# A change to a kernel

A Trainium2 kernel in raw Bass for eight cores. Each change is traced through the code before it is run; then its result is given, and at the end why.

## The inputs

From the reference program:

~~~python
D_MODEL = 1024
BATCH = 8
SEQ = 2048
DEPTH = 4
DEC_BATCH = 128
DEC_SEQ = 8
PAST_LEN = 16384
PAGE_SIZE = 128
POOL_WINDOWS = (2, 4, 8, 16)
N_POOL_GROUPS = len(POOL_WINDOWS)
POOL_GROUP_DIM = D_MODEL // 8
WIDTH_A = N_POOL_GROUPS * POOL_GROUP_DIM
POOL_BUF = max(POOL_WINDOWS) - 1
CHUNK = 128
N_SGU_HEADS = 8
SGU_HEAD_DIM = D_MODEL // N_SGU_HEADS
WIDTH_B = N_SGU_HEADS * SGU_HEAD_DIM
D_FF = 4 * D_MODEL
D_IN = WIDTH_A + 2 * WIDTH_B + 2 * D_MODEL
EPS = 1e-6
kernel_name = "pool_sgu_gated_hybrid_step"
def setup_inputs(seed: int = 0) -> dict:
    key = jax.random.key(seed)
    ks = jax.random.split(key, 24)
    f32 = jnp.float32
    def nrm(k, shape, scale):
        return jax.random.normal(k, shape, f32) * scale
    return {
        "x_prompt": nrm(ks[0], (BATCH, SEQ, D_MODEL), 1.0),
        "x_sample": nrm(ks[1], (DEC_BATCH, DEC_SEQ, D_MODEL), 1.0),
        "state_pool": nrm(ks[2], (DEPTH, DEC_BATCH, POOL_BUF, WIDTH_A), 1.0),
        "w_in": nrm(ks[3], (DEPTH, D_MODEL, D_IN), D_MODEL ** -0.5),
        "w_pool_grp": nrm(ks[4], (DEPTH, N_POOL_GROUPS, POOL_GROUP_DIM, POOL_GROUP_DIM), POOL_GROUP_DIM ** -0.5),
        "pool_scale": 1.0 + nrm(ks[5], (DEPTH, WIDTH_A), 0.1),
        "w_spatial": nrm(ks[6], (DEPTH, N_SGU_HEADS, CHUNK, CHUNK), 0.1),
        "b_spatial": 1.0 + nrm(ks[7], (DEPTH, N_SGU_HEADS, CHUNK), 0.1),
        "ln_v_g": 1.0 + nrm(ks[8], (DEPTH, WIDTH_B), 0.05),
        "ln_v_b": nrm(ks[9], (DEPTH, WIDTH_B), 0.02),
        "w_branch_a": nrm(ks[10], (DEPTH, WIDTH_A, D_MODEL), WIDTH_A ** -0.5),
        "w_branch_b": nrm(ks[11], (DEPTH, WIDTH_B, D_MODEL), WIDTH_B ** -0.5),
        "w_out": nrm(ks[12], (DEPTH, D_MODEL, D_MODEL), D_MODEL ** -0.5),
        "w_up": nrm(ks[13], (DEPTH, D_MODEL, D_FF), D_MODEL ** -0.5),
        "w_down": nrm(ks[14], (DEPTH, D_FF, D_MODEL), D_FF ** -0.5),
        "g_pre_mix": 1.0 + nrm(ks[15], (DEPTH, D_MODEL), 0.05),
        "g_post_mix": 1.0 + nrm(ks[16], (DEPTH, D_MODEL), 0.05),
        "g_pre_ffn": 1.0 + nrm(ks[17], (DEPTH, D_MODEL), 0.05),
        "g_post_ffn": 1.0 + nrm(ks[18], (DEPTH, D_MODEL), 0.05),
    }
~~~

## The kernel

This version passes the check below. Parts that the changes do not touch are left out, as marked.

~~~python
import numpy as np
from contextlib import ExitStack
import concourse.bass as bass
import concourse.mybir as mybir
from concourse.bass_utils import run_bass_kernel_spmd
F32 = mybir.dt.float32
BF16 = mybir.dt.bfloat16
AF = mybir.ActivationFunctionType
ALU = mybir.AluOpType
D = 1024
DEPTH = 4
NCORES = 8
SEQ = 2048
EPS = 1e-6
TMAX = 768
BLOCKS = [(0, 768, False), (768, 768, False), (1536, 512, True)]
NSLAB = 30
NSLOT = 8
AW = 896
NX = 9
ENGINES = ("pe", "act", "dve", "pool", "sp")
SL_A, SL_U, SL_V, SL_BA, SL_GA, SL_GB, SL_WO, SL_UP, SL_DN = 0, 1, 3, 5, 6, 8, 12, 14, 22
B11, B21, B12, B22 = 0, 2, 4, 6
DN_ORDER = [SL_DN + q for q in range(8)]
DN_SAMPLES = [SL_DN + q for q in (4, 5, 6, 7, 0, 1, 2, 3)]
SLAB_ORDER = list(range(SL_DN)) + DN_ORDER
SAMPLES_ORDER = list(range(SL_DN)) + DN_SAMPLES
EARLY_ORDER = [SL_V, SL_A, SL_U, SL_U + 1, SL_V + 1] + list(range(SL_BA, SL_DN)) + DN_SAMPLES
FIRST_ORDER = [0, 1, 2, 3, 4, 6, 5] + list(range(7, SL_DN)) + DN_ORDER
WHOLE = 8
SEEDED = (4, 5, 6, 7)
class Layer:
    def __init__(self, L):
        self.L, self.bi, self.l = L, L // DEPTH, L % DEPTH
        p0, npr, samp = BLOCKS[self.bi]
        self.npr, self.samp = npr, samp
        self.T = npr + (128 if samp else 0)
        self.NT = self.T // 128
        self.NP = self.NT // 2
        self.H = 128 * self.NP
        self.SBASE = 15 + npr
        self.first, self.last = L == 0, self.l == DEPTH - 1
        self.nxt = L + 1 if L + 1 < DEPTH * len(BLOCKS) else None
        self.nsamp = self.nxt is not None and BLOCKS[self.nxt // DEPTH][2]
        self.early = samp and self.l > 0
        self.M = 3 if self.l == 0 else self.NP
        self.mix = [(0, 128 * self.M), (128 * self.M, self.T - 128 * self.M)]
        self.mt = [list(range(self.M)), list(range(self.M, self.NT))]
        self.ffn = [(0, self.H), (self.H, self.T - self.H)]
        self.ft = [list(range(self.NP)), list(range(self.NP, self.NT))]
        self.W = self.T // 2
        self.wt = list(range(-(-self.W // 128)))
        used = [self.xs(i) for i in range(self.NT)] + ([self.xs(self.NT), SPK] if samp else [])
        self.free = [k for k in range(NX) if k not in used]
    def xs(self, i):
        return (6 * self.bi + i) % NX
    def late(self, i):
        return self.l == 0 and self.bi > 0 and i > 2
    def is_s(self, i):
        return self.samp and i == self.NT - 1
    def half(self, i):
        return 0 if i < self.M else 1
SPK = (6 * 2 + 6) % NX
LAYERS = [Layer(L) for L in range(DEPTH * len(BLOCKS))]
def layer_loads(L):
    y = LAYERS[L]
    return FIRST_ORDER if L == 0 else EARLY_ORDER if y.early else SAMPLES_ORDER if y.samp else SLAB_ORDER
LOADS = [(L, s) for L in range(len(LAYERS)) for s in layer_loads(L)]
LOAD_AT = {ls: n for n, ls in enumerate(LOADS)}
def mm_us(n, N):
    return n * (N / 2400.0 + 0.0025)
def act_us(N):
    return 0.17 + N / 1200.0
def dve_us(N, rate=1):
    return 0.15 + N / 960.0 / rate
SUMMED = {"P6": "T2", "P7": "T3", "P5": "T1", "P4": "T4"}
def slab_of(w, s8):
    return {"u": SL_U, "ga": SL_GA, "gb": SL_GB, "up": SL_UP}[w] + s8 * (2 if w == "gb" else 1)
def squared(y, j):
    return [("up", y.L, j, 0), ("up", y.L, j, 1)] if j < 4 * WHOLE else [("up", y.L, j)]
class Plan:
    def __init__(self):
        self.order = {e: [] for e in ENGINES}
        self.clk = {e: 0.0 for e in ENGINES}
        self.tdma = 0.0
        self.chains = []
        self.loaded = 0
        self.free_at = {}
        self.there = {}
        self.xin = {}
        self.hst_n = 0
        self.norm = {}
        self.hst_user = {}
        self.when = {}
    def put(self, e, us, ready, *step):
        end = max(self.clk[e], ready) + us
        self.clk[e] = end - (0.08 if e == "dve" else 0.0)
        self.order[e].append(step)
        self.when[step] = end + (0.26 if e == "pe" else 0.1)
        return self.when[step]
    def dma(self, e, us, lat, *step):
        self.clk[e] += 0.55 if e == "pool" else 0.05
        self.tdma = max(self.clk[e], self.tdma) + us
        self.order[e].append(step)
        return self.tdma + lat
    def start(self, chain):
        c = [0.0, False, chain, True]
        self.chains.append(c)
        self.advance(c)
        return c
    def advance(self, c):
        try:
            c[0], c[1] = next(c[2])
        except StopIteration:
            c[3] = False
            if c in self.chains:
                self.chains.remove(c)
    def flush(self, c):
        while c is not None and c[3]:
            self.advance(c)
    def pump(self, pe=True):
        while True:
            due = [c for c in self.chains if c[0] <= self.clk["pe"] and (pe or not c[1])]
            if not due:
                return
            self.advance(min(due, key=lambda c: c[0]))
    def drain(self):
        while self.chains:
            self.advance(min(self.chains, key=lambda c: c[0]))
    def load_next(self):
        if self.loaded < len(LOADS):
            L, s = LOADS[self.loaded]
            self.there[L, s] = self.dma("pool", 5.7, 2.0, "slab", L, s)
            self.loaded += 1
    def pace(self):
        while self.loaded < len(LOADS) and self.clk["pool"] <= self.clk["pe"]:
            n = self.loaded
            if n >= NSLOT and self.free_at.get(LOADS[n - NSLOT], 1e9) > self.clk["pe"]:
                return
            self.load_next()
    def need(self, L, *slabs):
        for s in slabs:
            while (L, s) not in self.there:
                self.load_next()
    def release(self, L, *slabs):
        for s in slabs:
            self.free_at[L, s] = self.clk["pe"]
    def mm(self, us, *step, after=()):
        self.pace()
        self.pump()
        return self.put("pe", us, max([0.0] + [self.when.get(k, 0.0) for k in after]), *step)
    def normed(self, nk, L, tiles):
        return [("htc", L, nk, i) for i in tiles]
# ... lines 154 to 168 left out
    def norm_of(self, nk, L, i, ready):
        yield ready(), False
        yield from self.norm_tail(nk, L, i, ready())
    def launch(self, key, chain):
        c = [0.0, False, chain, True]
        self.norm[key] = c
        self.chains.append(c)
        self.advance(c)
    def need_norm(self, nk, L, tiles):
        for i in tiles:
            self.flush(self.norm.get((nk, L, i)))
    def mix_chain(self, y, i, r0):
        a = self.put("act", 0.8, r0, "osq", y.L, i, 0)
        d = self.put("dve", 0.69, r0, "oog", y.L, i, 1)
        a = self.put("act", 0.8, d, "osq", y.L, i, 1)
        d = self.put("dve", 0.69, a - 0.8, "oog", y.L, i, 0)
        r = self.put("pool", 1.3, a, "mrs", y.L, i)
        yield r, False
        r = self.put("dve", 1.28, r, "xum", y.L, i)
        yield r, False
        yield from self.norm_tail("f", y.L, i, r)
    def final_chain(self, y, i, ready):
        yield ready, False
        r = self.put("pool", 1.3, ready, "frs", y.L, i)
        yield r, False
        r = self.put("dve", 1.55, r, "xuf", y.L, i)
        if not y.last:
            yield r, False
            yield from self.norm_tail("m", y.L + 1, i, r)
        else:
            self.dma("sp", 1.5, 6.0, "ystore", y.L, i)
    def stage_x(self, y, i):
        self.clk["sp"] = max(self.clk["sp"], self.clk["pe"])
        self.xin[y.bi, i] = self.dma("sp", 1.5, 20.0, "xstage", y.L, i)
        self.launch(("m", y.L, i), self.norm_of("m", y.L, i, lambda: self.xin[y.bi, i]))
    def load_x(self, y, i):
        self.xin[y.bi, i] = self.dma("sp", 1.5, 6.0, "xload", y.L, i)
# ... lines 206 to 236 left out
    def evac(self, r, N, *step):
        return self.put("act", act_us(N), r, *step)
    def a_stage(self, y, n, js=range(4)):
        self.need(y.L, SL_A)
        N = y.mix[n][1]
        for j in js:
            r = self.mm(mm_us(8, N), "a", y.L, n, j, after=self.normed("m", y.L, y.mt[n]))
            self.aev = self.evac(r, N, "a", y.L, n, j)
            self.pump(False)
    def u_stage(self, y, n, halves=(0, 1)):
        N = y.mix[n][1]
        for half in halves:
            self.need(y.L, SL_U + half)
            for hh in range(4):
                r = self.mm(mm_us(8, N), "u", y.L, n, half * 4 + hh)
                self.evac(r, N, "u", y.L, n, half * 4 + hh)
                self.pump(False)
    def ln_chain(self, y, i, ready):
        yield ready, False
        r = self.put("pool", 0.9, ready, "vrs", y.L, i)
        yield r, False
        self.put("dve", 1.0 if not y.is_s(i) else 2.0, r, "ln", y.L, i)
    def v_stage(self, y, i, halves=(0, 1)):
        for half in halves:
            self.need(y.L, SL_V + half)
            r = self.mm(mm_us(8, 512), "v", y.L, i, half, after=self.normed("m", y.L, [i]))
            r = self.evac(r, 512, "v", y.L, i, half)
            r = self.put("dve", 0.69, r, "bn", y.L, i, half)
            self.pump(False)
        if 1 not in halves:
            return
        r = self.put("dve", 0.21, r, "bnag", y.L, i)
        self.lns.append(self.start(self.ln_chain(y, i, r)))
# ... lines 270 to 283 left out
    def pool_proj(self, y, n):
        N = y.mix[n][1]
        for g in (3, 2, 1, 0):
            r = self.mm(mm_us(1, N), "pp", y.L, n, g)
            self.evac(r, N, "pp", y.L, n, g)
            self.pump(False)
    def gate(self, y, w, j, n):
        N = y.mix[n][1]
        self.need(y.L, (SL_GA + j // 4) if w == "ga" else (SL_GB + 2 * (j // 4)))
        r = self.mm(mm_us(8, N), w, y.L, j, n)
        self.evac(r, N, w, y.L, j, n)
        SG_OF[w, y.L, j, n] = self.sg_n
        SG_USER[self.sg_n] = (w, y.L, j, n)
        self.sg_n += 1
        self.pump(False)
    def branch_a(self, y, j, n):
        N = y.mix[n][1]
        self.need(y.L, SL_BA)
        r = self.mm(mm_us(4, N), "ba", y.L, j, n)
        self.put("dve", dve_us(N), r, "ba", y.L, j, n)
        self.pump(False)
    def spatial(self, y, h, n):
        N = y.mix[n][1]
        self.pump()
        r = self.put("pe", mm_us(N // 128, 140), 0.0, "sp", y.L, h, n)
        self.put("dve", 2 * dve_us(N), r, "sp", y.L, h, n)
    def branch_b(self, y, j, n):
        N = y.mix[n][1]
        for k in ((0, 1, 2) if j == 0 else (j + 2,)):
            if k < 8:
                self.gate(y, "gb", k, n)
        self.need(y.L, SL_GB + 1 + 2 * (j // 4))
        r = self.mm(mm_us(8, N), "bb", y.L, j, n)
        self.put("dve", 2 * dve_us(N), r, "bb", y.L, j, n)
        self.pump(False)
        if n == 1 and j in (3, 7):
            self.release(y.L, SL_GB + 2 * (j // 4), SL_GB + 1 + 2 * (j // 4))
    def out_proj(self, y, i):
        self.need(y.L, SL_WO, SL_WO + 1)
        for part in range(4):
            self.pump()
            r = self.put("pe", mm_us(4, 512), self.when.get(("bb", y.L, (2, 5, 6, 7)[part], y.half(i)), 0.0), "out", y.L, i, part)
        self.pump(False)
        self.launch(("f", y.L, i), self.mix_chain(y, i, r))
    def up_group(self, y, j, n):
        N = y.ffn[n][1]
        self.need(y.L, SL_UP + j // 4)
        r = self.mm(mm_us(8, N), "up", y.L, j, n, after=self.normed("f", y.L, y.ft[n]))
        r = self.evac(r, N, "up", y.L, j, n)
        self.put("dve", dve_us(N, 2), r, "up", y.L, j, n)
        self.pump(False)
    def prep(self, y, phase):
        L = 0 if y is None else y.nxt
        if phase == 0:
            self.put("dve", dve_us(1024, 2), 0.0, "wmt", L)
        elif phase == 1 and LAYERS[L].samp:
            for h0 in (0, 4):
                r = self.put("pe", 0.25, 0.0, "wst", L, h0)
                self.put("dve", 0.69, r, "wst", L, h0)
        elif phase == 2:
            for h0 in (0, 4):
                r = self.put("pe", 0.25, 0.0, "cm", L, h0)
                self.put("dve", 0.69, r, "cm", L, h0)
    def layer(self, y):
        L = y.L
# ... lines 349 to 357 left out
        for n in range(2):
# ... lines 359 to 381 left out
            elif n == 1:
                for half in range(2):
                    for m in range(2):
                        self.u_stage(y, m, (half,))
            if n == 1 and not y.first:
                self.pool_proj(y, 0)
            pooled = newest
            if not y.first:
                for i in y.mt[n]:
                    self.v_stage(y, i, (1,) if y.early and y.is_s(i) else (0, 1))
# ... lines 392 to 405 left out
        for j in range(8):
# ... lines 407 to 415 left out
            if j == 0:
                for c in self.lns:
                    self.flush(c)
                if y.nxt is not None:
                    self.dma("pool", 1.5, 2.0, "par", y.nxt)
                    self.dma("pool", 0.8, 2.0, "wpg", y.nxt)
# ... lines 422 to 441 left out
        self.need_norm("f", L, y.ft[0])
        for j in range(4 * WHOLE):
            self.up_group(y, j, 0)
        self.release(L, SL_WO, SL_WO + 1)
        self.put("pe", 0.9, 0.0, "scrub", L)
        if WHOLE < 8:
            self.need_norm("f", L, y.wt)
            for s8 in (WHOLE, WHOLE + 1):
                self.open_quads(y, "up", s8)
        self.need_norm("f", L, y.ft[1])
        if WHOLE < 8:
            for what in ("T1", "T3", "T2"):
                self.put("dve", dve_us(4 * y.W, 2), 0.0, "tsum", L, "f", what)
            for what in ("S3", "S2", "S14"):
                self.slab_sum(y, "up", WHOLE, what)
        for s8 in range(WHOLE):
            for jj in range(4):
                self.up_group(y, s8 * 4 + jj, 1)
            self.release(L, SL_UP + s8)
            if y.nxt is not None and s8 < 3:
                self.prep(y, s8)
            self.a21_sum(y, s8)
        if WHOLE < 8:
            self.put("dve", dve_us(4 * y.W, 2), 0.0, "tsum", L, "f", "T4")
        for s8 in range(WHOLE, 8):
            self.quads(y, "up", s8, s8 < WHOLE + 2, s8 + 1 if s8 < 7 else None)
            self.release(L, SL_UP + s8)
            if y.nxt is not None and WHOLE <= s8 < 3:
                self.prep(y, s8)
            self.a21_sum(y, s8)
        self.drain()
        self.dma("sp", 1.5, 2.0, "g", L, "post_f")
        if y.nxt is not None:
            self.dma("sp", 1.5, 2.0, "g", y.nxt, "pre_m")
        if y.last and y.nxt is not None:
            for i in range(3):
                self.load_x(LAYERS[y.nxt], i)
        self.down(y)
    def a21_sum(self, y, s8):
        if s8 < 4:
            self.put("dve", dve_us(4 * y.H, 2), 0.0, "asum", y.L, "S3", 4 * s8)
    def slab_sum(self, y, w, s8, what):
        self.need(y.L, slab_of(w, s8))
        us = dve_us(2048 if what == "S14" else 1024, 2)
        self.put("dve", us, self.there[y.L, slab_of(w, s8)], "ssum", y.L, w, s8, what)
    def product(self, y, w, s8, name, q, *after):
        self.need(y.L, slab_of(w, s8))
        return self.mm(mm_us(4, y.W), "wp", y.L, w, s8, name, q, after=after)
    def open_quads(self, y, w, s8):
        L = y.L
        for q in range(2):
            r = self.product(y, w, s8, "P1", q, *self.normed("f", L, y.wt))
            self.put("act", act_us(y.W), r, "wc", L, w, s8, "seed", q)
        for q in range(2):
            r = self.product(y, w, s8, "P2", q, ("wc", L, w, s8, "seed", q))
            self.put("act", act_us(y.W), r, "we", L, w, s8, "C11", q)
    def second_row(self, y, w, s8, name, q, r):
        yield r, False
        r = self.put("dve", dve_us(y.W), r, "wa", y.L, w, s8, name, q)
        yield r, False
        r = self.put("act", act_us(y.W), r, "we", y.L, w, s8, name, q)
        if name == "C21":
            yield r, False
            self.put("dve", dve_us(y.T, 2), r, "sq", y.L, 4 * s8 + 2 + q)
    def first_row(self, y, w, s8, q, r):
        yield r, False
        r = self.put("act", act_us(y.W), r, "we", y.L, w, s8, "C12", q)
        yield r, False
        self.put("dve", dve_us(y.T, 2), r, "sq", y.L, 4 * s8 + q)
    def quads(self, y, w, s8, opened, following):
        L = y.L
        for name in (("P6", "P7", "P5", "P4", "P3") if opened else ("P1", "P7", "P6", "P2", "P5", "P4", "P3")):
            for q in range(2):
                after = {"P1": [], "P2": [("wc", L, w, s8, "seed", q)],
                         "P7": [("ssum", L, w, s8, "S3"), ("tsum", L, "f", "T3")],
                         "P6": [("ssum", L, w, s8, "S2"), ("tsum", L, "f", "T2"), ("wc", L, w, s8, "seed", q)],
                         "P5": [("ssum", L, w, s8, "S14"), ("wc", L, w, s8, "u2", q)],
                         "P4": [("tsum", L, "f", "T4"), ("wc", L, w, s8, "p7", q)],
                         "P3": [("wa", L, w, s8, "C22", q)]}[name]
                r = self.product(y, w, s8, name, q, *after)
                if name in ("P1", "P7", "P6"):
                    self.put("act", act_us(y.W), r, "wc", L, w, s8, {"P1": "seed", "P7": "p7", "P6": "u2"}[name], q)
                elif name == "P2":
                    self.put("act", act_us(y.W), r, "we", L, w, s8, "C11", q)
                elif name == "P5":
                    self.start(self.second_row(y, w, s8, "C22", q, r))
                elif name == "P4":
                    self.start(self.second_row(y, w, s8, "C21", q, r))
                else:
                    self.start(self.first_row(y, w, s8, q, r))
            if following is not None and name == "P6":
                for what in ("S3", "S2"):
                    self.slab_sum(y, w, following, what)
            if following is not None and name == "P3":
                self.slab_sum(y, w, following, "S14")
    def wsum(self, y, what):
        sources = {"T3": (B12, B22), "T2": (B12, B11), "T4": (B21, B11), "T1": (B11, B22)}[what]
        for q in range(2):
            self.need(y.L, *[SL_DN + w + q for w in sources])
            self.put("dve", 2.28, 0.0, "wsum", y.L, what, q)
    def prod(self, y, name, p, w):
        L = y.L
        behind = {"P2": [("seed", L, p)], "P6": [("seed", L, p)], "P5": [("u2copy", L, p)], "P3": [("c22", L, p)],
                  "P4": [("addu", L, p)]}.get(name, [])
        for q in range(2):
            self.need(L, SL_DN + w + q)
            for k0 in (0, 4):
                self.pace()
                self.pump()
                after = behind + ([("wsum", L, SUMMED[name], q)] if name in SUMMED else [])
                r = self.put("pe", mm_us(4, 512), max([0.0] + [self.when.get(k, 0.0) for k in after]),
                             "dn", L, name, p, 2 * q + k0 // 4)
        self.pump(False)
        return r
    def asums(self, y, what):
        for k in range(0, 16, 4):
            self.put("dve", dve_us(4 * y.H, 2), 0.0, "asum", y.L, what, k)
    def std_tile(self, y, half):
        for part in range(4):
            self.pace()
            self.pump()
            r = self.put("pe", mm_us(8, 512), 0.0, "std", y.L, half, part)
        self.pump(False)
        a = self.put("act", 0.8, r, "dsq", y.L, "S", half)
        self.put("dve", 0.69, a, "dog", y.L, "S", half)
    def finish(self, y, i, ready):
        if y.last:
            self.ffn[i] = self.start(self.final_chain(y, i, ready))
        else:
            self.launch(("m", y.L + 1, i), self.final_chain(y, i, ready))
    def free_w(self, y, w):
        self.release(y.L, SL_DN + w, SL_DN + w + 1)
    def down(self, y):
        L, NP = y.L, y.NP
# ... lines 576 to 646 left out
    def make(self):
        self.sg_n = 0
        self.begin()
        for y in LAYERS:
            self.layer(y)
        self.drain()
        return self.order
HST_OF, SG_OF, SG_USER = {}, {}, {}
def pool_steps(y, g, kind, c0):
    fix = y.bi == 0 and kind == "p" and c0 == 0
    return [("sum", k) for k in range(g + 1)] + ([("fix", 0)] if fix else []) + [("diff", 0)] + ([("fixdiff", 0)] if fix else [])
class Counts:
    def __init__(self):
        self.table, self.total, self.sem, self.covered = {}, {}, {}, {}
        self.dry = True
    def again(self):
        self.total, self.covered, self.dry = {}, {}, False
    def tick(self, name, inc, *key):
        self.total[name] = self.total.get(name, 0) + inc
        self.table[key] = (name, self.total[name])
        return self.sem[name], inc
    def due(self, engine, *keys):
        out = []
        if not self.dry:
            for key in keys:
                name, value = self.table[key]
                if self.covered.get((engine, name), 0) < value:
                    self.covered[engine, name] = value
                    out.append((self.sem[name], value))
        return out
class Dry:
    def then_inc(self, sem, n):
        return self
    def same(self, *a, **k):
        return self
# ... lines 682 to 684 left out
    def __init__(self):
        self.of, self.before = {}, {}
        self.again()
    def again(self):
        self.tenant, self.next, self.held = {}, 0, set()
    def take(self, freed_by, *key):
        while self.next in self.held:
            self.next = (self.next + 1) % 8
        b = self.next
        self.next = (b + 1) % 8
        return b, self.give(b, freed_by, *key)
    def give(self, b, freed_by, *key):
        before = self.tenant.get(b)
        self.tenant[b] = freed_by
        self.of[key] = b
        if before:
            self.before[key] = before
        return before
SEMAPHORES = (["matmuls", "scalar_out", "vector_out", "gpsimd_out", "slab0b", "gpre_in", "gpost_in", "raw_in", "lnb_in", "late_in0", "late_in1", "late_in2",
# ... lines 704 to 706 left out
OUTPUTS = ["spp_out", "sps_out", "svs_out"] + [f"y_out{k}" for k in range(NX)]
def build():
    nc = bass.Bass("TRN2", target_bir_lowering=False, dynamic_dma_scratch_size=8192)
    def din(name, shape):
        return nc.dram_tensor(name, shape, F32, kind="ExternalInput").ap()
    def dout(name, shape):
        return nc.dram_tensor(name, shape, F32, kind="ExternalOutput").ap()
# ... lines 714 to 735 left out
    with es:
        C = Counts()
        for name in SEMAPHORES:
            C.sem[name] = es.enter_context(nc.semaphore("s_" + name))
        tick, due = C.tick, C.due
        banks = Banks()
        def sb(name, shape, dt):
            return es.enter_context(nc.sbuf_tensor(name, shape, dt))
# ... lines 744 to 773 left out
        ps = [es.enter_context(nc.psum_tensor(f"ps{i}", [128, 512], F32)) for i in range(8)]
# ... lines 775 to 780 left out
        class View:
            def __init__(self, y):
                T = y.T
                self.hT = hTb[:, 0:8 * T].rearrange("p (c t) -> p c t", c=8)
                self.B0 = R2[:, 0:8 * T].rearrange("p (c t) -> p c t", c=8)
                self.B2 = R2[:, 8 * T:16 * T].rearrange("p (c t) -> p c t", c=8)
                self.B3 = R2[:, 16 * T:24 * T].rearrange("p (i f) -> p i f", f=1024)
                self.dT = R2[:, 24 * T:28 * T].rearrange("p (c t) -> p c t", c=4)
                self.pT = R2[:, 28 * T:32 * T].rearrange("p (c t) -> p c t", c=4)
                self.fT = R2[:, 0:32 * T].rearrange("p (c t) -> p c t", c=32)
                self.og = R2[:, 16 * T:16 * T + y.NT * 2048].bitcast(F32).rearrange("p (i f) -> p i f", f=1024)
                self.psc = [[R2[:, e:e + 800].bitcast(F32) for e in at] for at in (
                    [16 * T - 3200 + 800 * k for k in range(4)],
                    [28 * T, 28 * T + 800, 16 * T + 3072, 16 * T + 3872])]
                self.stage = R2[:, 6144:12288].bitcast(F32).rearrange("p (i f) -> p i f", i=3)
                self.sx = aext[:, :, y.SBASE:y.SBASE + 368].rearrange("p g (q r) -> p g q r", r=23) if y.samp else None
                self.S2 = hTb[:, 0:16 * y.H].rearrange("p (c t) -> p c t", c=16)
                self.og22 = [R2[:, 1024 * p:1024 * p + 1024].bitcast(F32) for p in range(y.NP)]
                W = y.W
                t16 = nbs[:, :].bitcast(BF16)
                self.t = {"T1": t16[:, 0:4 * W], "T2": t16[:, 1536:1536 + 4 * W], "T3": sgs[:, 0:4 * W]}
                self.t = {k: v.rearrange("p (c t) -> p c t", c=4) for k, v in self.t.items()}
                self.t["T4"] = self.hT[:, 0:4, W:2 * W]
                self.s14 = x[:, y.free[0], :].bitcast(BF16).rearrange("p (c n) -> p c n", c=8)
                self.s2 = x[:, y.free[1], 0:512].bitcast(BF16).rearrange("p (c n) -> p c n", c=4)
                own = [tmps[:, 384 * i:384 * i + 384] for i in range(3)] + [x[:, y.free[1], 512:896]]
                self.u2 = [own[0][:, 0:W], own[1][:, 0:W]]
                self.p7 = [own[2][:, 0:W], own[3][:, 0:W]]
                self.lo, self.hi = slice(0, y.H), slice(y.H, 2 * y.H)
        views = [View(LAYERS[DEPTH * b]) for b in range(len(BLOCKS))]
        TS = BLOCKS[2][1] + 128
# ... lines 812 to 814 left out
        def q4(ap):
            return ap.rearrange("p (a f) -> p a f", a=4)
        def par(L):
            b = ([x[:, 6, 0:512], x[:, 7, 0:512], nb[0], nb[1]] if L == 0
                 else [R1[:, 512 * k:512 * k + 512] for k in range(4)])
            return (b[0].bitcast(BF16).rearrange("p (h t) -> p h t", h=8), b[1].bitcast(BF16),
                    [c.rearrange("p (h t) -> p h t", h=4) for c in b[2:]])
        def og12(y, p):
            return q4(og0[:, 3 + p, :]) if y.last else q4(x[:, y.free[p], 0:512])
        def ogs(y):
            return q4(og0[:, 5, :]) if y.last else q4(x[:, y.free[0], 512:1024])
        def slot(L, s):
            return wslot[LOAD_AT[L, s] % NSLOT]
        def slab(L, s, kc):
            return slot(L, s)[:, :].rearrange("p (k n) -> p k n", k=kc)
        def dma_at(L, s):
            return ("slab", L, s)
        def norm_in(y, nk, i):
            return views[y.bi].stage[:, i - 3, :] if nk == "m" and y.late(i) else x[:, y.xs(i), :]
        def x_dram(y, i, sample, prompt):
            r0 = BLOCKS[y.bi][0] + 128 * i
            return sample if y.is_s(i) else prompt[r0:r0 + 128, :]
        def tensor_program(pe):
            def bank(freed_by, *key):
                b, before = banks.take(freed_by, *key)
                for w in due("pe", *([before] if before else [])):
                    pe.wait_ge(*w)
                return ps[b]
            for kind, L, *k in plan["pe"]:
                y = LAYERS[L]
                V = views[y.bi]
                if kind == "idle":
                    p = bank(None, "idle")
                    for w in due("pe", ("junk0",)):
                        pe.wait_ge(*w)
                    for _ in range(2):
                        m = pe.matmul(p[:, :], lhsT=junk[:, 0:128], rhs=junk[:, :], start=True, stop=True)
                    m.then_inc(*tick("matmuls", 1, "mm", "idle"))
                elif kind == "tp":
                    nk, i = k
                    p = bank(("htc", L, nk, i), "tp", L, nk, i)[:, :].bitcast(BF16)
                    for w in due("pe", ("const", "ident"), ("hst", L, nk, i)):
                        pe.wait_ge(*w)
                    h = hst[HST_OF[nk, L, i]]
                    for c in range(8):
                        m = pe.transpose(out=p[:, c * 128:(c + 1) * 128], in_=h[:, c * 128:(c + 1) * 128], identity=ident16[:])
                    m.then_inc(*tick("matmuls", 1, "mm", "tp", L, nk, i))
                elif kind == "a":
                    n, j = k
                    n0, N = y.mix[n]
                    p = bank(("ev", "a", L, n, j), "a", L, n, j)
                    for w in due("pe", dma_at(L, SL_A), *[("htc", L, "m", i) for i in y.mt[n]]):
                        pe.wait_ge(*w)
                    if y.first and j > 1:
                        for w in due("pe", ("slab0b",)):
                            pe.wait_ge(*w)
                    wv = slab(L, SL_A, 8)
                    for c in range(8):
                        m = pe.matmul(p[:, 0:N], lhsT=wv[:, c, j * 128:(j + 1) * 128], rhs=V.hT[:, c, n0:n0 + N],
                                      start=c == 0, stop=c == 7)
                    m.then_inc(*tick("matmuls", 1, "mm", "a", L, n, j))
                elif kind == "u":
                    n, h = k
                    n0, N = y.mix[n]
                    p = bank(("ev", "u", L, n, h), "u", L, n, h)
                    for w in due("pe", dma_at(L, SL_U + h // 4), *[("htc", L, "m", i) for i in y.mt[n]]):
                        pe.wait_ge(*w)
                    wv = slab(L, SL_U + h // 4, 8)
                    for c in range(8):
# ... lines 884 to 967 left out
                elif kind == "up":
# ... lines 969 to 974 left out
                    for c in range(8):
                        m = pe.matmul(p[:, 0:N], lhsT=wv[:, c, (j % 4) * 128:(j % 4 + 1) * 128],
                                      rhs=V.hT[:, c, n0:n0 + N], start=c == 0, stop=c == 7)
                    m.then_inc(*tick("matmuls", 1, "mm", "up", L, j, n))
                elif kind == "wst":
                    (h0,) = k
# ... lines 981 to 1009 left out
                elif kind == "scrub":
                    for b in SEEDED:
# ... lines 1012 to 1014 left out
                        m = pe.matmul(ps[b][:, :], lhsT=ident16[:, :], rhs=ident16[:].unsqueeze(1).broadcast_to([128, 4, 128]),
                                      start=True, stop=True)
                        banks.held.add(b)
                    m.then_inc(*tick("matmuls", 1, "mm", "scrub", L))
                elif kind == "wp":
                    w8, s8, name, q = k
                    sid, W, cols = slab_of(w8, s8), y.W, slice(q * 128, q * 128 + 128)
# ... lines 1022 to 1024 left out
                    lhs, rhs, behind = {
                        "P1": (left[:, 0:4], lo[:, 0:4], [("htc", L, "f", i) for i in y.wt]),
                        "P2": (left[:, 4:8], lo[:, 4:8], [("htc", L, "f", i) for i in y.wt]),
                        "P3": (V.s14[:, 4:8], hi[:, 4:8], [("ssum", L, w8, s8, "S14"), ("htc", L, "f", y.NT - 1)]),
                        "P4": (right[:, 4:8], V.t["T4"], [("tsum", L, "f", "T4")]),
                        "P5": (V.s14[:, 0:4], V.t["T1"], [("ssum", L, w8, s8, "S14"), ("tsum", L, "f", "T1")]),
                        "P6": (V.s2, V.t["T2"], [("ssum", L, w8, s8, "S2"), ("tsum", L, "f", "T2")]),
                        "P7": (right[:, 0:4], V.t["T3"], [("ssum", L, w8, s8, "S3"), ("tsum", L, "f", "T3")])}[name]
                    if name == "P1":
                        acc = bank(("we", L, w8, s8, "C11", q), "A", L, w8, s8, q)
                    elif name == "P2":
                        acc = ps[banks.of["A", L, w8, s8, q]]
                        behind.append(("wc", L, w8, s8, "seed", q))
                    elif name == "P7":
                        acc = bank(("we", L, w8, s8, "C21", q), "E", L, w8, s8, q)
                    elif name == "P4":
                        acc = ps[banks.of["E", L, w8, s8, q]]
                        behind.append(("wc", L, w8, s8, "p7", q))
                    else:
                        acc = ps[banks.of["B", L, w8, s8, q]]
                        behind.append({"P6": ("wc", L, w8, s8, "seed", q), "P5": ("wc", L, w8, s8, "u2", q),
                                       "P3": ("wa", L, w8, s8, "C22", q)}[name])
                    if name == "P1":
                        banks.give(SEEDED[2 * (s8 % 2) + q], ("we", L, w8, s8, "C12", q), "B", L, w8, s8, q)
                    for w in due("pe", dma_at(L, sid), *behind):
                        pe.wait_ge(*w)
                    opens = name in ("P1", "P7")
                    for c in range(4):
                        m = pe.matmul(acc[:, 0:W], lhsT=lhs[:, c, cols], rhs=rhs[:, c, :], start=opens and c == 0,
                                      stop=c == 3, skip_group_check=not opens)
                    m.then_inc(*tick("matmuls", 1, "mm", "wp", L, w8, s8, name, q))
                elif kind == "dn":
                    name, t, part = k
                    q, k0 = part // 2, 4 * (part % 2)
                    behind = []
                    if part == 0:
                        if name == "P1":
                            pacc = bank(("dsq", L, "C11", t), "A", L, t)
                            banks.give(SEEDED[t], ("dog", L, "C12", t), "B", L, t)
                        elif name == "P7":
                            pacc = bank(("dog", L, "C21", t), "E", L, t)
                            banks.held.add(banks.of["E", L, t])
                        elif name == "P2":
                            pacc = ps[banks.of["A", L, t]]
# ... lines 1069 to 1072 left out
                        else:
                            pacc = ps[banks.of["B", L, t]]
                            behind = [{"P6": ("seed", L, t), "P5": ("u2copy", L, t), "P3": ("c22", L, t)}[name]]
                    at, src, t0, wq = {
                        "P1": (V.fT, 0, 0, B11), "P2": (V.fT, 16, 0, B21), "P3": (V.fT, 16, 0, B22), "P4": (V.fT, 16, y.H, B21),
                        "P5": (V.fT, 0, 0, B11), "P6": (V.S2, 0, 0, B11), "P7": (V.fT, 0, y.H, B12)}[name]
                    c0 = 8 * q + k0
                    made = {"P1": [t for c in range(c0, c0 + 4) for t in squared(y, c)],
                            "P2": [t for c in range(c0, c0 + 4) for t in squared(y, 16 + c)],
                            "P4": [t for c in range(c0, c0 + 4) for t in squared(y, 16 + c)],
                            "P3": [("asum", L, "S4", c0)], "P5": [("asum", L, "S1", c0)],
                            "P6": [("asum", L, "S2", c0)], "P7": [("asum", L, "S3", c0)]}[name]
                    for w in due("pe", ("wsum", L, SUMMED[name], q) if name in SUMMED else dma_at(L, SL_DN + wq + q), *behind, *made):
                        pe.wait_ge(*w)
                    wv = slab(L, SL_DN + wq + q, 8)
                    opens = name in ("P1", "P7")
                    for c in range(k0, k0 + 4):
                        m = pe.matmul(pacc[:, :], lhsT=at[:, src + 8 * q + c, t0 + 128 * t:t0 + 128 * t + 128], rhs=wv[:, c, :],
                                      start=opens and q == 0 and c == 0, stop=q == 1 and c == 7,
                                      skip_group_check=not opens)
                    m.then_inc(*tick("matmuls", 1, "mm", "dn", L, name, t, part))
                    if name == "P4" and part == 3:
                        banks.held.discard(SEEDED[t])
                        if t == y.NP - 1:
                            banks.held.clear()
        def scalar_program(act):
            def copy_out(p, out, scale=None, func=AF.Copy):
                if scale is None:
                    return act.activation(out=out, in_=p, func=func)
                return act.activation(out=out, in_=p, func=func, scale=scale)
            def square(p, i, ci, *key):
                for w in due("act", *junk_by):
                    act.wait_ge(*w)
                junk_by[:] = [key]
                return act.activation(out=junk[:, 0:512], in_=p, func=AF.Square, scale=1.0 / 32.0,
                                      accum_out=stt[:, i, ci:ci + 1])
            junk_by = []
            for kind, L, *k in plan["act"]:
                y = LAYERS[L]
                V = views[y.bi]
                if kind == "nsq":
                    nk, i = k
                    ready = (("xum", L, i) if nk == "f" else ("xuf", L - 1, i) if y.l
                             else ("xstage", L, i) if y.late(i) else ("xload", y.bi, i))
                    before = hst_before[L, nk, i]
# ... lines 1118 to 1135 left out
                elif kind == "u":
# ... lines 1137 to 1140 left out
                    if L:
                        for w in due("act", *[("xuf", L - 1, p) for p in range(LAYERS[L - 1].NP)]):
                            act.wait_ge(*w)
                    copy_out(ps[banks.of["u", L, n, h]][:, 0:N], V.B0[:, h, n0:n0 + N], func=AF.Gelu_apprx_tanh).then_inc(
# ... lines 1145 to 1163 left out
                elif kind in ("ga", "gb"):
                    j, n = k
                    N = y.mix[n][1]
# ... lines 1167 to 1172 left out
                elif kind == "osq":
# ... lines 1174 to 1176 left out
                    square(ps[banks.of["out", L, i, ci]][:, :], i, ci, "osq", L, i, ci).then_inc(*tick("scalar_out", 1, "osq", L, i, ci))
                elif kind == "up":
                    j, n = k
                    n0, N = y.ffn[n]
                    for w in due("act", ("mm", "up", L, j, n), *([("xum", L, i) for i in range(y.NT)] if j >= 16 else [])):
                        act.wait_ge(*w)
                    copy_out(ps[banks.of["up", L, j, n]][:, 0:N], V.fT[:, j, n0:n0 + N], func=AF.Relu).then_inc(
                        *tick("scalar_out", 1, "ev", "up", L, j, n))
                elif kind == "wc":
# ... lines 1186 to 1241 left out
        def sg_read(w, L, j, n):
            return ("ev", "ba", L, j, n) if w == "ga" else ("gated", L, j, n)
        def vector_program(dve):
            def multiply(out, a, b):
                return dve.tensor_tensor(out=out, in0=a, in1=b, op=ALU.mult)
            def add(out, a, b, op=ALU.add):
                return dve.tensor_tensor(out=out, in0=a, in1=b, op=op)
            psc_by, fix_by = {}, {}
            for kind, L, *k in plan["dve"]:
                y = LAYERS[L]
                V = views[y.bi]
# ... lines 1253 to 1286 left out
                    def ext(off, length):
                        return (aext[:, g, 15 + c0 + off:15 + c0 + off + length] if seg == "p"
                                else V.sx[:, g, :, 15 + off:15 + off + length])
                    def part(t, off, length):
                        return (t[:, 15 + off:15 + off + length] if seg == "p" else
                                t[:, 0:368].rearrange("p (q r) -> p q r", r=23)[:, :, 15 + off:15 + off + length])
# ... lines 1293 to 1427 left out
                elif kind == "up":
# ... lines 1429 to 1431 left out
                    for w in due("dve", ("ev", "up", L, j, n)):
                        dve.wait_ge(*w)
                    multiply(f, f, f).then_inc(*tick("vector_out", 1, "up", L, j, n))
                elif kind == "wmt":
                    for w in due("dve", ("raw", L), ("const", "tril")):
# ... lines 1437 to 1451 left out
                elif kind == "sq":
# ... lines 1453 to 1456 left out
                    f = V.fT[:, j, :]
                    multiply(f, f, f).then_inc(*tick("vector_out", 1, "up", L, j))
                elif kind == "wa":
                    w8, s8, name, q = k
# ... lines 1461 to 1470 left out
                elif kind == "tsum":
                    nk, what = k
                    W, B = y.W, {(r, c): V.hT[:, 4 * r - 4:4 * r, c * y.W - y.W:c * y.W] for r in (1, 2) for c in (1, 2)}
# ... lines 1474 to 1514 left out
                elif kind == "asum":
# ... lines 1516 to 1531 left out
                    for w in due("dve", *behind):
                        dve.wait_ge(*w)
                    add(out, a, b, ALU.subtract).then_inc(*tick("vector_out", 1, "asum", L, what, c))
                elif kind == "wsum":
                    what, q = k
# ... lines 1537 to 1604 left out
        def gpsimd_program(pool):
            def plus_eps(out, in0):
                return pool.tensor_scalar(out=out, in0=in0, scalar1=EPS, scalar2=None, op0=ALU.add)
            def rsqrt(col):
                return pool.tensor_tensor(out=col, in0=col, in1=mhalf[:, 0:1], op=ALU.pow)
# ... lines 1610 to 1629 left out
            for kind, L, *k in plan["pool"]:
# ... lines 1631 to 1680 left out
                elif kind in ("mrs", "frs"):
# ... lines 1682 to 1686 left out
                    elif i < 2 * y.NP:
                        sums = [("dsq", L, "C21", i - y.NP), ("dsq", L, "C22", i - y.NP)]
                    else:
                        sums = [("dsq", L, "S", 0), ("dsq", L, "S", 1)]
# ... lines 1691 to 1693 left out
                    for w in due("pool", (kind + "e", L, i)):
                        pool.wait_ge(*w)
                    pool.tensor_tensor(out=stt[:, i, 3:4], in0=stt[:, i, 1:2], in1=stt[:, i, 2:3], op=ALU.add).then_inc(
                        *tick("gpsimd_out", 1, kind + "s", L, i))
                    for w in due("pool", (kind + "s", L, i)):
                        pool.wait_ge(*w)
                    rsqrt(stt[:, i, 3:4]).then_inc(*tick("gpsimd_out", 1, kind, L, i))
                elif kind == "svs":
                    (j,) = k
                    if j == 2:
                        for w in due("pool", ("ln", L, y.NT - 1), ("lng", L)):
                            pool.wait_ge(*w)
                        m = pool.tensor_tensor(out=vsamp, in0=vsamp, in1=gb32, op=ALU.mult)
                    else:
                        for w in due("pool", ("svs", L, 2), ("lnb32", L)):
                            pool.wait_ge(*w)
                        m = pool.tensor_tensor(out=vsamp, in0=vsamp, in1=bb32, op=ALU.add)
                    m.then_inc(*tick("gpsimd_out", 1, "svs", L, j))
        def open_end(y):
            return ("mm", "wp", y.L, "up", 7, "P3", 1) if WHOLE < 8 else ("mm", "up", y.L, 31, 1)
        def sync_program(sp):
            def x_free(y, i):
                if y.bi == 0:
                    return []
                z = LAYERS[y.L - 1]
                there = [t for t in range(z.NT) if z.xs(t) == y.xs(i)]
                return ([("ystore", z.L, t) for t in there] if there
                        else [("xuf", z.L - 1, z.NP + p) for p in range(z.NP)] + [open_end(z)])
            for kind, L, *k in plan["sp"]:
                y = LAYERS[L]
                if kind == "xload":
                    (i,) = k
                    for w in due("sp", *x_free(y, i)):
                        sp.wait_ge(*w)
                    sp.dma_start(out=x[:, y.xs(i), :], in_=x_dram(y, i, xs, xp)).then_inc(
                        *tick(f"x_in{y.xs(i)}", 16, "xload", y.bi, i))
                elif kind == "xstage":
                    (i,) = k
                    for w in due("sp", ("mm", "dn", L - 1, "P5", LAYERS[L - 1].NP - 1, 3)):
                        sp.wait_ge(*w)
                    sp.dma_start(out=views[y.bi].stage[:, i - 3, :], in_=x_dram(y, i, xs, xp)).then_inc(
                        *tick(f"late_in{i - 3}", 16, "xstage", L, i))
                elif kind == "g":
                    (what,) = k
                    z = LAYERS[L - 1]
                    behind = {
# ... lines 1740 to 1793 left out
                elif kind == "ystore":
                    (i,) = k
                    for w in due("sp", ("xuf", L, i)):
                        sp.wait_ge(*w)
                    sp.dma_start(out=x_dram(y, i, ys, yp), in_=x[:, y.xs(i), :]).then_inc(
                        *tick(f"y_out{y.xs(i)}", 16, "ystore", L, i))
            if not C.dry:
                for name in OUTPUTS:
                    sp.wait_ge(C.sem[name], C.total[name])
# ... lines 1803 to 1812 left out
_CONSTS = None
def _consts():
    global _CONSTS
    if _CONSTS is None:
# ... lines 1817 to 1827 left out
        _CONSTS = dict(c_ident=ident, c_tril=tril, c_bmask=bmask, c_rep=rep, c_invcnt=invcnt)
# ... lines 1829 to 1831 left out
    def cut(w, r0, nr, c0, ncol):
        return w[r0:r0 + nr, c0:c0 + ncol].reshape(nr // 128, 128, ncol).transpose(1, 0, 2).reshape(128, 4096)
# ... lines 1834 to 1846 left out
_NC = None
def kernel(x_prompt, x_sample, state_pool, w_in, w_pool_grp, pool_scale, w_spatial, b_spatial,
# ... lines 1849 to 1852 left out
    if _NC is None:
        _NC = build()
    nc = _NC
    x_prompt = f(x_prompt); x_sample = f(x_sample); state_pool = f(state_pool)
    def columns(a):
        a = f(a)
        return a.reshape(DEPTH, -1, 128).transpose(2, 0, 1).reshape(128, -1)
# ... lines 1860 to 1879 left out
    def rows(a, q):
        return a.reshape(DEPTH, 128, 4, q, 15).transpose(0, 3, 4, 2, 1).reshape(DEPTH, q, 15, 512)
# ... lines 1882 to 1887 left out
~~~

## The check

Each version is built for the chip and then run in the instruction-level simulator with its race detector on. The run must end, and the outputs must be finite and agree with the reference within bounds. A version can fail by a data race, a semaphore race, a deadlock, NaN or inf, wrong values, a read of memory that it has not written, or a refusal by the build. The simulator fills memory that was never written with NaN and refuses most reads of bytes that still belong to an earlier tile.

## Change 1, to the kernel above

~~~diff
--- before.py
+++ after.py
@@ -27,7 +27,7 @@
 SAMPLES_ORDER = list(range(SL_DN)) + DN_SAMPLES
 EARLY_ORDER = [SL_V, SL_A, SL_U, SL_U + 1, SL_V + 1] + list(range(SL_BA, SL_DN)) + DN_SAMPLES
 FIRST_ORDER = [0, 1, 2, 3, 4, 6, 5] + list(range(7, SL_DN)) + DN_ORDER
-WHOLE = 8
+WHOLE = 2
 SEEDED = (4, 5, 6, 7)
 class Layer:
     def __init__(self, L):
@@ -460,7 +460,8 @@
             self.release(L, SL_UP + s8)
             if y.nxt is not None and s8 < 3:
                 self.prep(y, s8)
-            self.a21_sum(y, s8)
+            if s8 < 4:
+                self.start(self.a21_sum(y, s8))
         if WHOLE < 8:
             self.put("dve", dve_us(4 * y.W, 2), 0.0, "tsum", L, "f", "T4")
         for s8 in range(WHOLE, 8):
@@ -468,7 +469,8 @@
             self.release(L, SL_UP + s8)
             if y.nxt is not None and WHOLE <= s8 < 3:
                 self.prep(y, s8)
-            self.a21_sum(y, s8)
+            if s8 < 4:
+                self.start(self.a21_sum(y, s8))
         self.drain()
         self.dma("sp", 1.5, 2.0, "g", L, "post_f")
         if y.nxt is not None:
@@ -478,8 +480,10 @@
                 self.load_x(LAYERS[y.nxt], i)
         self.down(y)
     def a21_sum(self, y, s8):
-        if s8 < 4:
-            self.put("dve", dve_us(4 * y.H, 2), 0.0, "asum", y.L, "S3", 4 * s8)
+        made = [("up", y.L, j, n) if s8 < WHOLE else ("sq", y.L, j) for j in range(4 * s8, 4 * s8 + 4) for n in (0, 1)]
+        while not all(k in self.when for k in made[::1 if s8 < WHOLE else 2]):
+            yield self.clk["pe"] + 0.3, False
+        self.put("dve", dve_us(4 * y.H, 2), 0.0, "asum", y.L, "S3", 4 * s8)
     def slab_sum(self, y, w, s8, what):
         self.need(y.L, slab_of(w, s8))
         us = dve_us(2048 if what == "S14" else 1024, 2)
~~~

### Trace

**Step 1. The diff, hunk by hunk.**
- `WHOLE = 8` becomes 2. Up slabs 2 to 7 now go through `open_quads`, `quads`, `tsum` and `slab_sum`. These touch PSUM banks 0 to 7, `nbs`, `sgs`, `tmps`, free `x` tiles and hT.
- In the whole-slab loop, `self.a21_sum(y, s8)` becomes `self.start(self.a21_sum(y, s8))` under `if s8 < 4`.
- The same is done in the quad loop.
- `a21_sum` becomes a generator. It yields until its producers are in `self.when`, then puts the DVE step `asum S3`.

**Step 2. Are the producer keys real, and does the generator end?**
`put` stores `self.when[step]`. For s8 = 0, `made` holds ("up", L, 0..3, 0/1), which `up_group` puts. That key is shared by the PE, ACT and DVE steps. It exists once the PE put is made, but no `pump` runs between that put and the DVE put of the same group. The chain is started after all four groups of the slab, so at s8 = 0 and 1 it ends in its first `advance`. `start` appends the chain first, and the StopIteration branch removes it.

For s8 = 2, `made` is ("sq", L, 8), ("sq", L, 8), ("sq", L, 9) and so on; `made[::2]` is sq 8 to 11. `first_row` puts sq 4\*2+q = 8, 9 and `second_row` (C21) puts 10, 11. All four exist. s8 = 3 gives 12 to 15 in the same way. The keys match.

**Step 3. Can the planner spin for ever?**
`pump` advances only chains with `c[0] <= clk["pe"]`. An unfinished a21 chain returns `clk["pe"] + 0.3`, so it is not due again in that pump.

`drain` is different: it always takes the minimum. An unfinished a21 chain at pe + 0.3 would be chosen for ever if its sq chain stood later than that. The question is whether one is unfinished at `self.drain()`. The later one, s8 = 3, starts before quads(4) to quads(7). Each of those has 14 products of `mm_us(4, 384)`, about 0.65 us, so 9.1 us per slab. DVE work per slab is 4 wa at 0.55, 4 sq at 0.55 and three ssums of 0.68, 0.68 and 1.22, about 7 us. ACT has 14 passes of 0.49, about 6.9 us. Chains therefore advance within a slab or so, and sq 12 to 15 are put long before the drain. With W = 320 the ratio is similar. The spin is not reached.

**Step 4. DVE queue order.**
A direct put after `quads(2)` could have placed `asum S3 8` ahead of sq 8 to 11, which still sat in chains. The program waits on `squared(y, j)`; for j >= 8 that is ("up", L, j), which the `sq` branch ticks. The DVE queue is in order, so that order would hang. The generator places the asum behind the last sq. For j < 8, `squared` names ("up", L, j, 0) and ("up", L, j, 1), ticked in the `up` branch. The names agree on both sides of 4\*WHOLE = 8.

**Step 5. Does the early S3 destroy anything still wanted?**
P7 in `dn` reads `V.fT` at src 0, t0 = y.H, after `asum S3`, so S3 replaces the A21 place. Each asum covers four chunks, and the square of those chunks writes them before. No later `wp` reads fT. The passing version runs S3 in this phase too. The exact asum operands are left out.

**Step 6. Banks 0 to 3 and the held banks.**
`scrub` adds banks 4 to 7 to `held`, after 8 groups now instead of 32. Opening takes A for slab 2 in a, a+1 and for slab 3 in a+2, a+3. P2 reuses its own A bank. B is `SEEDED[2 * (s8 % 2) + q]`: slab 2 in 4, 5; slab 3 in 6, 7; slab 4 again in 4, 5.

The next group, `up` 0 n = 1, takes bank a and waits for `we C11` of slab 2. P2 of that slab is earlier on PE and the ACT steps are already put, so this is satisfied. Eight groups go round twice. quads(2) then puts E in a, a+1. `cm` takes a+2, a+3 where there is a next layer, and quads(3) puts E in a, a+1 behind `we C21` of slab 2. In slab 4, P1 takes a+2, a+3 and P7 takes a, a+1 behind `we C21` of slab 3.

**Step 7. Can ACT order turn those bank waits into a cycle?**
A cycle needs `we C21(2, q)` on ACT behind `wc p7(3, 0)`. Between P4(2, 1) and P7(3, 0) stand two P3, possibly `cm`, and two P6, at least 2.6 us. The C21 chain needs about 0.26 + 0.55 + 0.1 us plus DVE queueing. P3 is timed behind `wa C22`, which holds the PE clock to DVE. No cycle follows, though the margin rests on the model clock.

A `tp` between P1(2, 0) and P2(2, 0) is the other case. Three of them would be needed to come round to bank a. The remaining f norms are spaced by more than a microsecond of DVE work each, and 8 groups of about 1.3 us come first, so three do not fit there.

**Step 8. Accumulation bits.**
P6, P5 and P3 write B without `start`, onto an ACT seed. The Trainium skill says that ACT writes leave the bits alone and that a matmul without first_mm adds where the bit is set. `scrub` sets them on all 512 columns of banks 4 to 7, and `held` keeps any `start=True` matmul out of them. P2 and P4 add to banks opened by P1 and P7. The down phase uses the same scrubbed banks, discarding each only at its P4 part 3.

**Step 9. Buffers.**
T1 and T2 are bf16 [0:1536) and [1536:3072) in `nbs`. T3 is 1536 in `sgs`. T4 overwrites hT chunks 0 to 3, columns W to 2W, and is planned after the last n = 1 group; P3 reads chunks 4 to 7 of hi and is untouched.

s14 needs 2048 bf16, one whole `x` tile. s2 is 1024 bf16 in [0:512) and the p7 half sits in [512:896). Block 2 has used xs 3 to 7, 8 and 0, so free = [1, 2], enough for both. Block 0 uses free 6, 7, the next block's first `xload` targets. `x_free` waits on `open_end(z)`, now ("mm", "wp", L, "up", 7, "P3", 1). That P3 waits `wa C22` for q = 1, and P5 and P6 precede it, which covers s14, s2 and p7.

The waits inside `tsum`, `ssum`, `wc`, `we`, `wa` and `sq`, including those of ssum against an earlier block's `ystore`, are left out.

**Step 10. Slots and precision.**
Opening needs UP+2 and UP+3. UP+3 reuses the slot loaded eight earlier, GB+1, already released. The pool's own slot waits are left out. bf16 sums in the up product add rounding, as the down product's do already; the size against the check's bound cannot be formed here.

**Step 11. Forecast.**
No printed line leads to a fault. The riskiest new access is S3 over fT for slabs 2 and 3, closed by `while not all(k in self.when ...)` and by `squared`. What remains is unseen waits on reused buffers (a race), then precision, then the bank order of step 7. A pass is the forecast.

Verdict before the run: it passes the check (chance of passing: 71 in 100).

### Result

The version failed with a data race.

~~~text
RaceCondition: Single-core race (core 0)
WRITE(x) without proper synchronization with prior op READ(x) which is Activation instruction #859, but this WRITE is only synchronized with Activation instructions through #855. The current op is SDMA packets on HWDGE queue of SP (qSPDynamicHW) engines 0,1,2,3,4,5,6,7,8,9,10,11,12,13,14,15 (#37 on engine 0).
Prior Instruction I-26616 : ACT Activation out=[dt.bfloat16@R2_set+24192:[[24576, 128], [1, 384]]] in=[dt.float32@x_set+7680:[[9216, 128], [1, 384]], 0, 1, 0] func=ActivationFunctionType.Relu  update:S[s_scalar_out]++1
Current Instruction I-41819 :  SP DMACopy out=[dt.float32@x_set+7168:[[9216, 128], [1, 1024]]] in=[dt.float32@xp_set+917504:[[1024, 128], [1, 1024]]] queue=qSPDynamicHW mode=Copy oob_is_err=True cce_op=AluOpType.bypass single_packet=False ant_dge_precooked=True  update:S[s_x_in7]+=16
~~~

## Trying a fix

The SP DMA of the message writes `x` tile 7 (7168 = 7*1024) from prompt row 896: the `xload` of tile 1 of block 1. The prior operation, ACT #859, reads 384 floats at 7680, which is `own[3]`, the `p7` half for q = 1 in `x[:, y.free[1], 512:896]`. Its output 24192 = 31*768 + 384 is chunk 31 of fT, so it is the `we` step of C21, slab 7, q = 1. `x_free` ends in `open_end(z)`. With `WHOLE = 2` that is P3 of slab 7, which waits for `wa` C22 and not for the C21 chain started after P4. The message grants ACT only through #855. The repair must also wait for that `we`, keeping P3 for the PE reads of s14 and s2. `x_free` is the place, as left-out callers may use `open_end` as one key.

~~~diff
--- before.py
+++ after.py
@@ -1723,5 +1723,6 @@
                 there = [t for t in range(z.NT) if z.xs(t) == y.xs(i)]
                 return ([("ystore", z.L, t) for t in there] if there
-                        else [("xuf", z.L - 1, z.NP + p) for p in range(z.NP)] + [open_end(z)])
+                        else [("xuf", z.L - 1, z.NP + p) for p in range(z.NP)] + [open_end(z)]
+                        + ([("we", z.L, "up", 7, "C21", 1)] if WHOLE < 8 else []))
             for kind, L, *k in plan["sp"]:
                 y = LAYERS[L]
~~~

The key is the one `bank` already takes as the freer of E, so it is ticked. ACT is in order and this is the last step on the `p7` halves, so both the read and the earlier `wa` are covered. That `we` depends on no later SP load, so no cycle arises, and block 2's loads get the same wait. The remaining risk is another missing wait hidden behind this race, on `nbs`, `sgs`, `tmps` or an earlier `ystore`, and the bf16 rounding. Chance of passing: 77 in 100.

The patched version deadlocked.

~~~text
DeadlockException: Deadlock detected!
simulate(): machine quiescent with 5 timeline(s) still parked — deadlock:
  Core 0: PE waits for DVE, DVE waits for PE.
  Core 0: PE is stuck at I-20752 (EventSemaphore, just before kernel.py:864): s_vector_out (Sem102) is 3318 and must be >= 3320. DVE I-37901 (TensorCopy, kernel.py:1429) would add 1, but comes 1 instruction after I-37900, where DVE is stuck; 675 more instructions would add to it.
  Core 0: DVE is stuck at I-37900 (EventSemaphore, just before kernel.py:1429): s_matmuls (Sem100) is 3465 and must be >= 3466. PE I-20760 (Matmult, kernel.py:864) would add 1, but comes 8 instructions after I-20752, where PE is stuck; 635 more instructions would add to it.
[cut]
~~~

### A second try, on top of the first

The race is no longer what is reported; a deadlock shows instead, with no SP wait in its two printed stuck engines. Line 864 is the transpose of a `tp` step. PE waits for vector_out 3320 before its eight transposes, I-20753 to I-20760. DVE stands at 3318; its next tick, 3319, copies that `tp` and waits for matmul 3466, which I-20760 gives. So the `tp` took a bank whose freer is the DVE step after its own `htc`. `take` rotates blindly, and the planner times `tp` without banks. After 3466 only 635 ticks remain, about two layers, so the freer is likely a `dog` in the down phase. `WHOLE = 2` moves chains and `scrub`, hence the rotation. A `tp` must pass over any bank whose freer DVE runs after its `htc`. The message is cut.

~~~diff
--- before.py
+++ after.py
@@ -857,4 +857,10 @@
                 elif kind == "tp":
                     nk, i = k
+                    steps, mine = plan["dve"], ("htc", L, nk, i)
+                    later = set(steps[steps.index(mine):]) if mine in steps else set()
+                    for _ in range(8):
+                        if banks.next not in banks.held and banks.tenant.get(banks.next) not in later:
+                            break
+                        banks.next = (banks.next + 1) % 8
                     p = bank(("htc", L, nk, i), "tp", L, nk, i)[:, :].bitcast(BF16)
                     for w in due("pe", ("const", "ident"), ("hst", L, nk, i)):
~~~

The choice depends only on the plan, so the dry and real passes agree, and a `tp` no longer waits for a DVE step behind its own copy. If every bank that is not held were late, the old choice would stand. The printed freer keys are taken to equal the step names. Skipping a bank shifts the rotation, so another order cycle through ACT or DVE, or a race hidden by this stop, may show. That keeps the chance moderate. Chance of passing: 57 in 100.

The patched version passed the check.

The run confirms both patches together, not on a chip. The first try misnames the reader: "the `we` step of C21" writes token column 0, while the message has column 384, so #859 is C22. Waiting for C21, "the last step on the `p7` halves", orders more than needed, since C21 sits on ACT after C22. The `dog` freer and the key match were guesses at left-out lines. The pass shows only that the key of the freer met here matched a step name, since without a match the patch would have changed no bank. A freer recorded under a key that is not a step name would not be skipped. Skipped banks give up strict rotation.

## Why change 1 failed

A refill must be ordered after every use of the bytes that it overwrites; the rule comes from message and code. P3 with q = 1 waits for the DVE sum of C22, and the ACT `we` of C22 follows that sum too, so P3 and `we` are unordered siblings. A chip has no other ordering here either, so C22 could be read from new x rows (not run). With `WHOLE = 8` no `wp` or `we` step ran, which protected the passing kernel.

The second fault has its own rule. A PE step that needs a bank must not wait for a step that depends on that same PE step. Here the freer stood behind the step's own copy in the DVE queue. In-order queues turn such a choice of bank into a deadlock, whatever the planner's clock says.

The trace in hindsight. Step 9 went wrong. It said "That P3 waits `wa C22` for q = 1, and P5 and P6 precede it, which covers s14, s2 and p7." That covers the reads by matmuls and the DVE sum, but it assumed that `wa` was the last user of the p7 tile. `second_row` prints `wa` and then `"we", y.L, w, s8, name, q` on ACT, a reader of the sum. Listing `we` as a user of that tile, then looking for it in `x_free`, would have exposed the missing wait before the run. The destination of `wa` is not printed; the message's address shows it.

Step 7 looked for cycles only among `wp` steps and for a `tp` between P1 and P2. It did not compare the freer of a `tp`'s bank with the `htc` of that `tp` in DVE order, which is where the deadlock lay. Its "at least 2.6 us" is reckoned for W = 384; with W = 320 and no `cm` the four products take about 2.2 us. Step 6 counts `cm` but neither `wst`, which `prep` puts after slab 1 where the next layer has samples, nor the `tp` steps that fall between the groups. A `wst` takes a bank too, so "quads(2) then puts E in a, a+1" does not hold in every layer.

Step 11's "No printed line leads to a fault" was false. It put a race first among the leftover risks but only as unseen waits, while the deciding wait was printed in `open_end`, and it put the bank order last. The patched version needed both mended.

To carry over. When a change makes scratch live in a buffer that a later DMA refills, list every reader and writer of the scratch on every engine and check that the DMA is ordered after each of them. A wait on a sibling on another engine that only shares a producer with that reader does not order the reader. When a change also moves a bank rotation, check for each bank taken that its freer does not stand behind the taker's own copy in one queue, and does not depend on the taker in any other way.
